# A change to a kernel

A Trainium2 kernel in Tile. Each change is traced through the code before it is run; then its result is given, and at the end why.

## The inputs

From the reference program:

~~~python
D_MODEL = 1024
BATCH = 1
SEQ = 256
DEPTH = 1
D_POOL = D_MODEL // 2
POOL_WINDOWS = (2, 4, 8, 16)
N_POOL_GROUPS = len(POOL_WINDOWS)
POOL_GROUP_DIM = D_POOL // N_POOL_GROUPS
V_HEAD_DIM = 64
N_HEADS = (D_MODEL // 2) // V_HEAD_DIM
D_ATTN = N_HEADS * V_HEAD_DIM
D_MIX = D_POOL + D_ATTN
QK_NOPE_DIM = 64
QK_ROPE_DIM = 32
QK_DIM = QK_NOPE_DIM + QK_ROPE_DIM
Q_LORA_RANK = D_MODEL // 4
KV_LORA_RANK = D_MODEL // 8
ROPE_THETA = 10000.0
Q_BLOCK = 128
D_IN_PROJ = D_POOL + Q_LORA_RANK + KV_LORA_RANK + QK_ROPE_DIM
N_EXPERTS = 32
TOP_K = 4
D_EXPERT = D_MODEL
SWIGLU_ALPHA = 1.702
SWIGLU_LIMIT = 7.0
MOE_BLOCK = 128
RMS_EPS = 1e-6
HEAD_DIM = 64
N_HEADS_2 = D_MODEL // HEAD_DIM
ML_HEADS = N_HEADS_2 // 4
FOX_HEADS = (N_HEADS_2 - ML_HEADS) // 2
MOBA_HEADS = N_HEADS_2 - ML_HEADS - FOX_HEADS
FOX_W = FOX_HEADS * HEAD_DIM
ML_W = ML_HEADS * HEAD_DIM
MOBA_W = MOBA_HEADS * HEAD_DIM
ML_CHUNK = 64
ML_CONV = 4
MOBA_BLOCK = 256
MOBA_TOPK = 3
ALIBI_MAX = 8.0
def setup_inputs(seed=0):
    out = dict(first_inputs(seed))
    for name, value in second_inputs(seed + 1).items():
        if name != "x":
            out[name + "_2"] = value
    return out
def setup_inputs(seed=0):
    import zlib
    import numpy as np
    out = dict(_drawn_inputs(seed))
    spreads = {}
    factors = {'b_gate_up': 8.0,
     'b_down': 8.0,
     'b_ada_2': 5.238,
     'norm1_g_2': 8.0,
     'norm2_g_2': 8.0,
     'fox_f_bias_2': 8.0,
     'fox_q_g_2': 8.0,
     'fox_k_g_2': 8.0,
     'ml_conv_b_2': 64.0,
     'ml_i_bias_2': 64.0,
     'ml_f_bias_2': 8.0,
     'ml_h_g_2': 53.041,
     'moba_q_g_2': 8.0,
     'moba_k_g_2': 8.0}
    for name, (base, spread) in spreads.items():
        noise = np.random.default_rng([zlib.crc32(name.encode()), seed]).standard_normal(out[name].shape)
        drawn = base * np.exp(spread * noise) if base else spread * noise
        out[name] = __import__('jax').numpy.asarray(drawn.astype(out[name].dtype))
    for name, factor in factors.items():
        out[name] = (out[name] * factor).astype(out[name].dtype)
    return out
~~~

## The kernel

This version passes the check below. Parts that the changes do not touch are left out, as marked.

~~~python
import math
from contextlib import contextmanager
import numpy as np
import concourse.bass as bass
import concourse.tile as tile
from concourse import mybir
from concourse._compat import with_exitstack
F32 = mybir.dt.float32
F32R = mybir.dt.float32r
BF = mybir.dt.bfloat16
I32 = mybir.dt.int32
U32 = mybir.dt.uint32
AF = mybir.ActivationFunctionType
OP = mybir.AluOpType
AX = mybir.AxisListType
PSUM = bass.MemoryType.PSUM
P = 128
T = 256
NT = 2
D = 1024
KD = 8
E = 32
CAP = 64
GRP = 4
OVF = 20
NH = 8
FOX, ML, MOBA = 6, 4, 6
FF = 2816
EPS = 1e-6
NEG = -1.0e30
# ... lines 31 to 41 stand in the diff
        ("g_final", 8), ("pool_scale", 4), ("b_pool", 4))
ROWS = ("b_router", "fox_f_bias_2", "ml_i_bias_2", "ml_f_bias_2")
COLS = {}
NVEC = 0
# ... lines 46 to 51 stand in the diff
    for name, n in VECS:
        v = arrays.pop(name).reshape(-1)
        if v.size == 64:
            v = np.concatenate([v, v])
        cols.append(v.reshape(n, P).T)
    rows = np.concatenate([arrays.pop(name).reshape(1, -1) for name in ROWS], axis=1)
    cols.append(np.repeat(rows, P, axis=0))
    cols.append(np.ascontiguousarray(arrays.pop("positions").reshape(NT, P).T).view(np.float32))
    arrays["vecs"] = np.ascontiguousarray(np.concatenate(cols, axis=1))
    arrays["w_router"] = np.ascontiguousarray(arrays["w_router"].reshape(KD, P, E).transpose(1, 0, 2))
    bias = arrays["b_gate_up"].reshape(E, 2, 2, 512).transpose(2, 0, 1, 3)
    arrays["bias"] = np.ascontiguousarray(np.repeat(bias[:, None], 2, axis=1).reshape(P, 2, 512))
    def block(name, k, nk, o, n):
# ... lines 65 to 76 stand in the diff
    return arrays
def specs():
    out = []
    def add(key, *src):
        out.append((key, src))
# ... lines 82 to 93 left out
    for g in HEAD:
        if g == "pool":
            add("w_pool", "w_pool", 0, 4, 0, P)
        elif g == "ada":
            ada(1)
        elif g < 2:
            add(("w_op", g), "w_out", 0, 4, g * 512, 512)
# ... lines 101 to 114 stand in the diff
            dn(e)
    off = {"fq": (0, 384), "fk": (384, 384), "fv": (768, 390), "mqk": (1158, 512), "mv": (1670, 256),
           "mo": (1926, 264), "bq": (2190, 384), "bk": (2574, 384), "bv": (2958, 384)}
    for g in PROJ:
        if isinstance(g, int):
# ... lines 120 to 134 left out
ADA = [(0, 2048, k, 1) for k in range(8)] + [(2048, 2048, k, 1) for k in range(8)] + [
    (4096, 1024, k, 2) for k in range(0, 8, 2)] + [(5120, 1024, k, 2) for k in range(0, 8, 2)]
# ... lines 137 to 143 stand in the diff
ASTEP = 2
QSTEP = (0, 1)
ADAT = (10, 11, 13, 15, 15, 15, 16, 17, 18, 20, 20, 20, 20)
F1 = 2
HT = 3
# ... lines 149 to 171 stand in the diff
        n = len(bb.instructions)
        yield
        last = {}
        info = mybir.DependencyInfo(mybir.DependencyClass.NoSync, mybir.DependencyReason.DATA)
        for i in bb.instructions[n:]:
            if i.engine in engines:
                if i.engine in last:
                    self.tc.add_manual_dep(i, last[i.engine], info, reason="ordered")
                last[i.engine] = i.name
    def nm(self, s):
        self.uid += 1
        return f"{s}_{self.uid}"
    def tl(self, pool, shape, tag, bufs=1, dt=F32):
        return pool.tile(shape, dt, name=self.nm(tag), tag=tag, bufs=bufs)
    def acc(self):
        return self.ps.tile([P, 512], F32, name=self.nm("acc"), tag="acc", bufs=4)
    def tr(self):
        return self.ps.tile([P, 512], F32, name=self.nm("tr"), tag="tr", bufs=4)
# ... lines 190 to 211 stand in the diff
                self.slots.remove(g)
            self.held_by[key] = got
            v = self.granule(got[0], len(got))[:shape[0], :n]
            if len(shape) == 3:
                v = v.rearrange("p (a b) -> p a b", a=shape[1])
# ... lines 217 to 225 stand in the diff
        if tag == "c":
            return self.ringp.tile([P, RING_W], dt, name=self.nm("cols"), tag=f"cols{i % 2}", bufs=1)
        return self.granule((SPL if tag == "s" else BIG)[i % (3 if tag == "s" else 2)])
    def big(self, shape, dt, tag="b"):
        n = 1
        for d in shape[1:]:
            n *= d
# ... lines 233 to 245 stand in the diff
        self.slots += self.held_by.pop(key)
        self.pump()
# ... lines 248 to 254 left out
    def mm(self, out, l, r, start, stop):
        self.nc.tensor.matmul(out, lhsT=l, rhs=r, start=start, stop=stop, skip_group_check=True)
# ... lines 257 to 262 left out
    def split(self, w, pool=None, gain=None, pin=False):
        nc = self.nc
        hi, lo = self.halves(w, self.pair() if pool is None else None, pool)
        if gain is None:
            i = nc.scalar.copy(hi, w)
            j = nc.vector.tensor_tensor(lo, w, hi, op=OP.subtract)
            if pin:
                self.tc.keep_in_program_order(i)
                self.tc.keep_in_program_order(j)
# ... lines 272 to 276 left out
    def halves(self, w, t, pool=None):
# ... lines 278 to 280 left out
        if pool is None:
            hi, lo = t[:, :n], t[:, RING_W // 2:RING_W // 2 + n]
# ... lines 283 to 317 left out
    def meansq(self, dst, src, n, scratch):
        self.nc.scalar.activation(scratch, src, AF.Square, bias=0.0, scale=1.0 / math.sqrt(n), accum_out=dst)
    def warm(self, n):
        p = self.tr()
        for i in range(n):
            self.nc.tensor.transpose(p[:, :P], self.ident, self.ident)
    def rows_T(self, src, nk, k0, tt, hi, lo):
        nc = self.nc
        for g in range(0, nk, 4):
            p = self.tr()
            for j in range(4):
                nc.tensor.transpose(p[:, j * P:(j + 1) * P], src[:, (g + j) * P:(g + j + 1) * P], self.ident)
            t = p.rearrange("p (a b) -> p a b", a=4)
            dh, dl = (d[:, k0 + g:k0 + g + 4, tt * P:(tt + 1) * P] for d in (hi, lo))
            nc.scalar.copy(dh, t)
            nc.vector.tensor_tensor(dl, t, dh, op=OP.subtract)
    def plan_loads(self):
        a, at = self.a, 0
        for key, src in specs():
            if src[0] == "moe":
                _, e, i, k, n = src
# ... lines 339 to 346 stand in the diff
                at += P * nk * n
                if nk == 1 and key == "w_kv_b" or (key[0] == "ada" and nk == 1):
                    w, shape = w.rearrange("(p b) -> p b", p=P), [P, n]
                    if key[0] == "ada":
# ... lines 351 to 353 left out
                self.plan(key, w, shape)
    def constants(self):
# ... lines 356 to 359 left out
        self.x = c.tile([P, NT, D], F32, name="x")
        xs = a["x"].rearrange("b (t p) d -> p (b t) d", p=P)
        for tt in range(NT):
            self.tc.keep_in_program_order(nc.sync.dma_start(self.x[:, tt, :], xs[:, tt, :]))
# ... lines 364 to 368 left out
        self.ident = c.tile([P, P], F32, name="ident")
        nc.gpsimd.memset(self.ident, 1.0)
        nc.gpsimd.affine_select(self.ident, self.ident, pattern=[[1, P]], compare_op=OP.is_equal, fill=0.0, base=0,
# ... lines 372 to 396 left out
    def constants3(self):
# ... lines 398 to 401 left out
        for q in range(4):
            r = slice(32 * q, 32 * q + 32)
            nc.gpsimd.tensor_copy(self.selb[r, q // 2, :], self.ident[r, r])
    def rope_tables(self, hp):
# ... lines 406 to 410 left out
        for i in range(16):
            g.tensor_scalar(ang[:, :, i], pf, float(np.float32(10000.0) ** np.float32(-i / 16.0)), None, op0=OP.mult)
# ... lines 413 to 441 left out
    def rope(self, hp, dst, src, tt, heads):
# ... lines 443 to 446 left out
        x1, x2 = src[:, :, 0:16], src[:, :, 16:32]
# ... lines 448 to 454 left out
    def attention(self, pool, n, scores, bias_of, val, scale, finish, bank, point, columns=False):
        nc = self.nc
        for h in range(0, n, 2):
# ... lines 458 to 479 left out
            for i in range(2):
                p = self.tr()
                for j in range(3):
                    nc.tensor.transpose(p[:, j * P:(j + 1) * P], s[:, i, j * P:(j + 1) * P], self.ident)
# ... lines 484 to 500 left out
            point(h, 2)
            finish(h, p[:, :T].rearrange("p (t h d) -> p t h d", t=2, h=2), r[:, :, :, None].to_broadcast([P, 2, 2, 64]))
# ... lines 503 to 509 stand in the diff
            scr = tl(hp, [P, D], "scr", 1, BF)
            self.route_tiles(hp)
# ... lines 512 to 516 left out
            wr = lambda k: self.split(self.chunk(("w_r", min(k, 4)))[:, k % 4 * (k > 3):][:, :2], hp, ga(k))
            ws = []
            with self.ordered(ET.Activation, ET.DVE, ET.PE):
# ... lines 520 to 523 left out
                for tt in range(NT):
                    self.meansq(ms[:, tt:tt + 1], self.x[:, tt, :], D, scr)
# ... lines 526 to 537 left out
            for k in range(0, KD, 2):
# ... lines 539 to 542 left out
                if k != 4:
                    self.release(("w_r", min(k, 4)))
# ... lines 545 to 555 left out
            for tt in range(NT):
# ... lines 557 to 561 left out
                for j in range(3):
                    nc.tensor.transpose(p[:, j * P:(j + 1) * P], lat[:, j * P:(j + 1) * P], self.ident)
# ... lines 564 to 570 left out
            wq = self.chunk("w_q_b")
            qT = self.big([96, NH, T], F32, "c")
            kT = self.big([96, NH, T], F32, "c")
            for tt in range(NT):
# ... lines 575 to 583 left out
                for h in range(0, NH, 4):
                    p = self.tr()
                    for j in range(4):
                        nc.tensor.transpose(p[:96, j * P:(j + 1) * P], q[:, h + j, :], self.ident)
                    nc.scalar.copy(qT[:, h:h + 4, tt * P:(tt + 1) * P], p[:96].rearrange("p (a b) -> p a b", a=4))
            self.release("w_q_b")
            wkv = self.chunk("w_kv_b").rearrange("p (h d) -> p h d", h=NH)
# ... lines 591 to 593 left out
            for tt in range(NT):
                nc.tensor.transpose(p[:96, tt * P:(tt + 1) * P], krz[:, tt, :], self.ident)
# ... lines 596 to 607 left out
            self.release("w_kv_b")
# ... lines 609 to 619 left out
            def flush():
                while late:
                    i, ya = late.pop()
                    q = self.tr()
                    for tt in range(NT):
                        nc.tensor.transpose(q[:, tt * P:(tt + 1) * P], ya[:, tt, :], self.ident)
# ... lines 626 to 629 left out
            def wsplit(k, n):
                if k < 4:
                    return self.split(self.chunk(("w_op", n))[:, k:k + 2, :], hp, self.vcol("g_out_pool", k, 2))
                w = self.chunk(("w_out", k))[:, :, n * 512:(n + 1) * 512]
# ... lines 634 to 645 left out
            def fill():
# ... lines 647 to 649 left out
                for n in range(2):
# ... lines 651 to 655 left out
                    self.release(("w_op", n))
# ... lines 657 to 661 left out
            def between(h, c):
# ... lines 663 to 669 left out
                if i == 3:
# ... lines 671 to 675 left out
                    self.release(("w_out", 4))
# ... lines 677 to 689 left out
            self.release(("w_out", 6))
            self.route(hp)
    def pool_setup(self, hp):
        nc, tl, a = self.nc, self.tl, self.a
# ... lines 694 to 700 left out
        for g, w in enumerate((2, 4, 8, 16)):
# ... lines 702 to 707 left out
            g_.tensor_tensor(mg[:, g, 144:272], mg[:, g, 0:P], self.ident, op=OP.subtract)
# ... lines 709 to 711 left out
            g_.tensor_tensor(mg[:, g, 0:P], mg[:, g, 0:P], self.ident, op=OP.subtract)
    def pool_in(self, hp, H, rx, gain):
        nc, tl = self.nc, self.tl
        pu = [self.acc(), self.acc()]
        for k in range(0, KD, 2):
            w = self.split(self.chunk(("w_u", k - k % 4))[:, k % 4:k % 4 + 2, :], hp, gain(k))
# ... lines 718 to 723 left out
        for tt in range(NT):
            nc.scalar.activation(u[:, tt, :], pu[tt], AF.Copy, scale=rx[:, tt:tt + 1])
        return u
    def pool_out(self, hp, u, Mh, Ml, ms):
        nc, tl, mg = self.nc, self.tl, self.mg
        w = self.chunk("w_pool")
# ... lines 730 to 749 left out
        self.release("w_pool")
        p = self.tr()
        for tt in range(NT):
# ... lines 753 to 767 left out
    def ada_step(self, n):
        nc = self.nc
        for i in range(self.adan, self.adan + n):
            o, m, k, nk = ADA[i]
            first, last = i in GRPS, i + 1 in GRPS
            w = self.chunk(("ada", i)).rearrange("p a (b c) -> p (a b) c", c=512)
            if MODE[i] == "d":
                for j in range(4):
# ... lines 776 to 780 left out
                    self.tc.keep_in_program_order(ins)
                if not first:
                    self.release(self.aacc[0])
                self.aacc = ("ada", i), w
                if not last:
# ... lines 786 to 789 left out
            if self.aacc and (last or MODE[i] == "p"):
# ... lines 791 to 795 left out
            for x, (key, w, cs) in enumerate(pieces):
                for j in range(4):
                    ins = nc.tensor.matmul(self.adap[32 * j:32 * j + 32, :], lhsT=cs[j].to_broadcast([P, 32]), rhs=w[:, j],
                                           start=self.adas, stop=last and x == len(pieces) - 1, skip_group_check=True,
                                           tile_position=(0, 32 * j))
                    if j == 0:
                        self.tc.keep_in_program_order(ins)
                self.adas = False
                self.release(key)
            if last:
# ... lines 806 to 809 left out
    def ada_finish(self, o, m):
# ... lines 811 to 813 left out
        for i in range(4):
            nc.tensor.transpose(p[:, i * P:(i + 1) * P], self.mr[:, i * P:(i + 1) * P], self.ident)
# ... lines 816 to 831 left out
    def rowbc(self, dst, colsl, scale=1.0):
        nc = self.nc
        for n in range(2):
            p = self.tr()
            for j in range(4):
                k = n * 4 + j
                self.mm(p[:, j * P:(j + 1) * P], colsl[:, k:k + 1].to_broadcast([P, P]), self.ident, True, True)
            nc.scalar.activation(dst[:, n * 512:(n + 1) * 512], p, AF.Copy, scale=scale)
    def route_tiles(self, hp):
        tl = self.tl
# ... lines 842 to 847 left out
    def route_setup(self, hp):
        c, tl = self.const, self.tl
        self.hh = self.big([P, NT, D], F32R, "c")
        self.hl = self.big([P, NT, D], F32R, "c")
        self.hT.append(tl(hp, [P, 1024], "wh", 3).rearrange("p (a b) -> p a b", a=4))
        self.lp = self.tr()
        self.G, self.rk, self.sel = (c.tile([P, NT, E], F32, name=n) for n in ("G", "rk", "sel"))
        self.rf = c.tile([P, NT], F32, name="rf")
    def route_part(self, tt, n, scr):
# ... lines 857 to 860 left out
        for j in range(4):
            nc.tensor.transpose(p[:, j * P:(j + 1) * P], x[:, j * P:(j + 1) * P], self.ident)
        self.meansq(self.hs[:, tt, n:n + 1], x, D, scr[:, sl])
# ... lines 864 to 869 left out
    def route_split(self, tt, n):
# ... lines 871 to 874 left out
        lo = nc.vector.tensor_tensor(self.hl[:, tt, sl], x, self.hh[:, tt, sl], op=OP.subtract)
        if n:
            self.tc.keep_in_program_order(hi)
            self.tc.keep_in_program_order(lo)
    def route(self, hp):
        nc, tl = self.nc, self.tl
        sel = self.sel
        lg, v8, i8, if8 = self.rt
        for tt in range(NT):
# ... lines 884 to 904 left out
    def gate_values(self, mp):
        nc, sel = self.nc, self.sel
        lg, v8 = self.rt[:2]
        ex = self.tl(mp, [P, NT, E], "ex")
        nv = self.tl(mp, [P, NT], "nv")
        gs = self.tl(mp, [P, NT], "gs")
        keep = self.tc.keep_in_program_order
        keep(nc.vector.tensor_scalar(nv, v8[:, :, 0], -1.0, None, op0=OP.mult))
        for tt in range(NT):
            keep(nc.scalar.activation(ex[:, tt, :], lg[:, tt, :], AF.Exp, bias=nv[:, tt:tt + 1], scale=1.0))
        for tt in range(NT):
# ... lines 916 to 918 left out
        for tt in range(NT):
            nc.vector.tensor_scalar(self.G[:, tt, :], ex[:, tt, :], gs[:, tt:tt + 1], None, op0=OP.mult)
    def counts(self, mp):
        nc = self.nc
        p = self.tr()
        for tt in range(NT):
            self.mm(p[:, 0:E], self.ones, self.sel[:, tt, :], tt == 0, tt == 1)
        cm = self.tl(mp, [P, 1], "cm")
        nc.vector.tensor_reduce(out=cm, in_=p[:, 0:E], axis=AX.X, op=OP.max)
        self.cmax = mp.tile([P, 1], I32, name="cmax")
        nc.vector.tensor_copy(self.cmax, cm)
        self.cnt = mp.tile([P, E], I32, name="cnt")
        nc.vector.tensor_copy(self.cnt, p[:, 0:E])
        self.Go = mp.tile([P, NT, E], F32, name="Go")
# ... lines 933 to 938 stand in the diff
            xg, ST, pend = {}, {}, {}
            PM = {}
            acts, turned = {}, {}
            def select(g):
                e0 = g * GRP
                Pm = tl(mp, [P, NT, GRP, CAP], "Pm", 1, F32R)
                for tt in range(NT):
                    nc.vector.tensor_tensor(Pm[:, tt], self.rk[:, tt, e0:e0 + GRP][:, :, None].to_broadcast([P, GRP, CAP]),
                                            self.iota_c[:, None, :].to_broadcast([P, GRP, CAP]), op=OP.is_equal)
                PM[g] = Pm
            def scale(g):
                rg = tl(mp, [P, GRP * CAP], "rg")
# ... lines 951 to 956 left out
            def part(g, p, k, i):
                src = (self.hh, self.hl)[i]
                for j in range(2):
                    for tt in range(NT):
                        self.mm(p[:, j * 256:(j + 1) * 256], src[:, tt, (k + j) * P:(k + j + 1) * P],
                                PM[g][:, tt].rearrange("p a b -> p (a b)"), i + j + tt == 0, i == 1 and tt == 1)
            def evac(g, p, k, rg):
                x = tl(mp, [P, 2, GRP * CAP], "xg", 4)
# ... lines 965 to 973 left out
            def gather_first():
# ... lines 975 to 983 left out
                self.gate_values(mp)
            def scat_T(g):
                s_ = tl(mp, [P, GRP, T], "ST", 1, F32R)
                for e in range(0, GRP, 2):
                    p = self.tr()
                    for j in range(2):
                        for tt in range(NT):
                            for s in range(2):
                                self.mm(p[64 * s:64 * s + 64, j * T + tt * P:j * T + (tt + 1) * P],
                                        PM[g][:, tt, e + j].bitcast(F32), self.ident, True, True)
                    nc.vector.tensor_copy(s_[:, e:e + 2, :], p.rearrange("p (a b) -> p a b", a=2))
                ST[g] = s_
            def gate_up(e, rg, hooks):
                g, i = divmod(e, GRP)
                pg, pu = self.acc(), self.acc()
                sb = tl(mp, [P, 2, CAP], "sb", 2, F32R)
                nc.gpsimd.tensor_copy(sb, self.selb[:, :, e:e + 1].to_broadcast([P, 2, CAP]))
# ... lines 1001 to 1014 stand in the diff
                        hooks[k]()
                acts[e] = self.swiglu(mp, pg, pu)
            def turn(e):
                act = acts.pop(e)
                p = self.tr()
                for j in range(4):
                    nc.tensor.transpose(p[:, j * P:(j + 1) * P], act[:, j * P:(j + 1) * P], self.ident)
                aT = turned[e] = tl(mp, [P, 4, P], "aT", 1)
                nc.scalar.activation(aT.rearrange("p a b -> p (a b)"), p, AF.Copy, scale=0.5)
                if e == E - 1:
                    self.tc.keep_in_program_order(self.table(6))
# ... lines 1026 to 1039 stand in the diff
                j = nc.vector.tensor_tensor(yl, pd, yh, op=OP.subtract)
                if e == E - 1:
# ... lines 1042 to 1048 stand in the diff
                    for w, hi, lo in self.pre:
                        keep(nc.scalar.copy(hi, w))
                pend[e] = yh, yl
            def scatter(e):
                g, i = divmod(e, GRP)
                ys = pend.pop(e)
                for tt in range(NT):
                    for s in range(2):
                        p = self.tr()
                        for j in range(2):
                            ins = nc.tensor.matmul(p, lhsT=ST[g][64 * s:64 * s + 64, i, tt * P:(tt + 1) * P],
                                                   rhs=ys[j][64 * s:64 * s + 64, :], start=j == 0, stop=j == 1)
                            self.tc.keep_in_program_order(ins)
                        d = self.x[:, tt, s * 512:(s + 1) * 512]
# ... lines 1063 to 1083 stand in the diff
                hooks = {}
                if e - 2 in pend:
# ... lines 1086 to 1092 left out
                if e == 0:
                    self.counts(mp)
                    self.late_constants()
# ... lines 1096 to 1101 stand in the diff
                    rg = scale(e // GRP + 1)
                if e in (OVF, E - 1):
                    turn(e)
                    scatter(e - 1)
                    if e // GRP not in ST:
                        scat_T(e // GRP)
# ... lines 1108 to 1115 stand in the diff
            self.y = self.granule(YAT).rearrange("p (a b) -> p a b", a=NT)
            self.s = self.const.tile([P, NT, 4], F32, name="sz")
            scr = tl(mp, [P, D], "sg", 1, BF)
            def sums(tt, h):
# ... lines 1120 to 1122 left out
                if tt and h:
                    nc.vector.tensor_tensor_reduce(out=scr[:, sl], in0=x[:, tt, sl], in1=x[:, tt, sl], scale=1.0 / D,
                                                   scalar=0.0, op0=OP.mult, op1=OP.add, accum_out=s[:, h:h + 1])
                else:
                    self.meansq(s[:, h:h + 1], x[:, tt, sl], D, scr[:, sl])
                self.meansq(s[:, 2 + h:3 + h], y[:, tt, sl], D, scr[:, sl])
# ... lines 1129 to 1132 left out
    def swiglu(self, mp, pg, pu):
        nc = self.nc
        gc = mp.tile([P, 512], F32, name=self.nm("gc"), tag="gc", bufs=1)
        sg = mp.tile([P, 512], F32, name=self.nm("sg"), tag="sg", bufs=1)
        uc = mp.tile([P, 512], F32, name=self.nm("uc"), tag="uc", bufs=1)
# ... lines 1138 to 1143 left out
    def overflow(self, mp, room):
        nc, tc, a = self.nc, self.tc, self.a
        wm = a["moe"]
        bg = a["b_gate_up"].rearrange("l e n -> (l e) n")
        def piece(src):
            w = mp.tile([P, 512], F32, name=self.nm("ow"), tag="Pm", bufs=1)
            nc.gpsimd.dma_start(w, src)
            return w
        def expert(e, tt, hT):
            pd = [self.acc(), self.acc()]
            for n in range(2):
                ps = [self.acc(), self.acc()]
# ... lines 1156 to 1163 stand in the diff
                    c = i * 1024 + n * 512
                    b = room[:, 1024 + 512 * i:1536 + 512 * i]
                    nc.gpsimd.dma_start(b, bg[e:e + 1, c:c + 512].to_broadcast([P, 512]))
                    nc.vector.tensor_tensor(b, ps[i], b, op=OP.add)
                    gu.append(b)
                act = self.swiglu(mp, gu[0], gu[1])
                p = self.tr()
                for j in range(4):
                    nc.tensor.transpose(p[:, j * P:(j + 1) * P], act[:, j * P:(j + 1) * P], self.ident)
                aT = mp.tile([P, 4, P], F32, name=self.nm("oT"), tag="aT", bufs=1)
# ... lines 1174 to 1181 stand in the diff
                nc.vector.scalar_tensor_tensor(d, pd[i], self.Go[:, tt, e:e + 1], d, op0=OP.mult, op1=OP.add)
        eng = [mybir.EngineType.PE, mybir.EngineType.Activation, mybir.EngineType.DVE, mybir.EngineType.Pool]
        m = nc.values_load(self.cmax[0:1, 0:1], engines=eng, min_val=0, max_val=T)
        with tc.If(m > CAP):
            for tt in range(NT):
                hT = room[:, :1024].rearrange("p (a b) -> p a b", a=KD)
                for g in range(0, KD, 4):
# ... lines 1189 to 1193 left out
                    for j in range(4):
                        nc.tensor.transpose(p[:, j * P:(j + 1) * P], h[:, j * P:(j + 1) * P], self.ident)
# ... lines 1196 to 1211 left out
    def row_scale(self, bp, r):
        nc = self.nc
        p = self.tr()
        for tt in range(NT):
            i = nc.tensor.matmul(p[:, tt * P:(tt + 1) * P], lhsT=r[:, tt:tt + 1].to_broadcast([P, P]), rhs=self.ident,
                                 start=True, stop=True)
            self.tc.keep_in_program_order(i)
# ... lines 1219 to 1221 left out
    def columns(self, x):
        ps = []
        for k in range(0, KD, 2):
            p = self.acc().rearrange("p (a b) -> p a b", a=2)
            for j in range(2):
                for tt in range(NT):
                    self.nc.tensor.transpose(p[:, j, tt * P:(tt + 1) * P], x[:, tt, (k + j) * P:(k + j + 1) * P], self.ident)
# ... lines 1229 to 1241 left out
    def block2(self):
        nc, x, tl = self.nc, self.x, self.tl
        with self.tc.tile_pool(name="bp", bufs=1, reuse_waits="tile") as bp:
# ... lines 1245 to 1255 left out
            low = lambda w, hi, lo: self.tc.keep_in_program_order(nc.vector.tensor_tensor(lo, w, hi, op=OP.subtract))
# ... lines 1257 to 1265 left out
            def rescale():
                for tt in range(NT):
                    i = nc.scalar.activation(x[:, tt, :], y[:, tt, :], AF.Copy, scale=r1[:, tt:tt + 1])
                    self.tc.keep_in_program_order(i)
            g2 = self.tl(bp, [P, D], "g2")
# ... lines 1271 to 1276 left out
            scr = tl(bp, [P, D], "scr", 1, BF)
            s = tl(bp, [P, NT, 2], "vy")
            v = tl(bp, [P, NT], "vx")
            for tt in range(NT):
                for h in range(2):
                    self.meansq(s[:, tt, h:h + 1], x[:, tt, h * 512:(h + 1) * 512], D, scr[:, :512])
# ... lines 1283 to 1289 left out
    def mixer(self, bp, Xh, Xl, g2, rescale):
        nc, x = self.nc, self.x
        def tl(shape, tag, bufs=1, dt=F32):
            return self.tl(bp, shape, tag, bufs, dt)
        def proj(name, n, p):
            for h in range(2):
                w = self.chunk((name, h))
                for q in range(2):
# ... lines 1298 to 1303 left out
                    if q:
                        self.release((name, h))
                    yield
        def xs(name, n):
            p = [self.acc(), self.acc()]
            for _ in proj(name, n, p):
                pass
            return p
        def take(gen, n):
            for _ in range(n):
                next(gen, None)
        def heads(p, out, gain):
# ... lines 1316 to 1325 left out
            def transposed():
                for tt in range(NT):
                    q = self.tr()
                    for j in range(3):
                        nc.tensor.transpose(q[:, j * P:(j + 1) * P], sq[:, tt, j * P:(j + 1) * P], self.ident)
# ... lines 1331 to 1338 left out
        def to_Y(k, y, gain=None):
            p = self.tr()
            for tt in range(NT):
                nc.tensor.transpose(p[:, tt * P:(tt + 1) * P], y[:, tt, :], self.ident)
# ... lines 1343 to 1353 left out
        fv = tl([P, NT, 384], "v")
# ... lines 1355 to 1357 left out
        def p_fv():
            p = xs("fv", 390)
            for tt in range(NT):
                nc.scalar.copy(fv[:, tt, :], p[tt][:, :384])
# ... lines 1362 to 1526 left out
        def fill2():
            t = None
            for name, dst, gain in (("bq", qT1, self.qg[:, 1:2]), ("bk", kT1, None), ("bv", None, None)):
                p = [self.acc(), self.acc()]
                for i, _ in enumerate(proj(name, 384, p)):
# ... lines 1532 to 1539 left out
        def slopes(n):
            if not al:
                al.append(tl([P, MOBA, T], "al"))
            for h in range(n, n + 2):
                i = nc.vector.scalar_tensor_tensor(al[0][:, h, :], self.dist, 2.0 ** (-8.0 * (h + 1) / MOBA), self.mask,
                                                   op0=OP.mult, op1=OP.add)
                self.tc.keep_in_program_order(i)
        def wo():
            po = [[self.acc(), self.acc()], [self.acc(), self.acc()]]
            ws = {}
            def prepare(k):
                ws[k] = self.split(self.chunk(("wo2", k - k % 2))[:, k % 2, :])
            def early(q):
                w = self.chunk(("fg", 0))
                self.pre.append(self.split(w[:, 4 * q:4 * q + 4, :], pin=True))
            def part(k, tt, n, last):
                l = (Yh[:, k, tt * P:(tt + 1) * P], Yl[:, k, tt * P:(tt + 1) * P])
                self.mm3(po[tt][n], l, [t[:, n * 512:(n + 1) * 512] for t in ws[k]], k == 0, last)
            def add(tt, n):
                d = self.x[:, tt, n * 512:(n + 1) * 512]
                t = tl([P, 512], "sq", 2)
                keep = self.tc.keep_in_program_order
                keep(nc.vector.tensor_tensor(t, po[tt][n], self.g1[0][:, n * 512:(n + 1) * 512], op=OP.mult))
                keep(nc.vector.tensor_tensor(d, t, d, op=OP.add))
            self.pre = []
            prepare(0)
            for k in range(KD - 2):
                prepare(k + 1)
                for n in range(2):
                    for tt in range(NT):
                        part(k, tt, n, False)
                    if n and k % 2:
                        self.release(("wo2", k - 1))
# ... lines 1573 to 1582 left out
            self.release(("wo2", KD - 2))
# ... lines 1584 to 1586 left out
        self.kept.add(YAT)
        self.pump()
        def ada():
            self.ada_to(next(self.adat))
            if self.adan >= 16 and not self.g1:
                self.g1.append(tl([P, D], "q4", 3))
# ... lines 1593 to 1640 left out
        self.tc.keep_in_program_order(self.table(6))
        flush()
        take(f3, 20)
    def ffn(self, bp, Xh, Xl, g2):
# ... lines 1645 to 1648 left out
        def up(b):
            ps = [self.tr(), self.tr()]
            for q in range(2):
                for i, key in enumerate((("fg", b), ("fu", b))):
                    w = self.chunk(key)
# ... lines 1654 to 1662 left out
            self.release(("fg", b))
            self.release(("fu", b))
# ... lines 1665 to 1675 left out
        def down(b):
            w = self.chunk(("fd", b))
# ... lines 1678 to 1686 left out
            self.release(("fd", b))
# ... lines 1688 to 1695 left out
        for tt in range(NT):
# ... lines 1697 to 1702 left out
                nc.sync.dma_start(self.out[0, tt * P:(tt + 1) * P, sl], d)
@with_exitstack
# ... lines 1705 to 1711 stand in the diff
    n.block2()
_OUTS = [((1, 256, 1024), "float32")]
def kernel(**inputs):
# ... lines 1715 to 1720 left out
    arrays, args = {}, {}
    for name, a in pack(inputs).items():
        arrays[f"in_{name}_dram"] = a
        args[name] = nc.dram_tensor(f"in_{name}_dram", a.shape, _mybir.dt.from_np(a.dtype), kind="ExternalInput").ap()
# ... lines 1725 to 1728 left out
    r = _run(nc, [arrays], core_ids=[0])
    return r.results[0]["out_0_dram"]
~~~

## The check

Each version is built for the chip and then run in the instruction-level simulator with its race detector on. The run must end, and the outputs must be finite and agree with the reference within bounds. A version can fail by a data race, a semaphore race, a deadlock, NaN or inf, wrong values, a read of memory that it has not written, or a refusal by the build. The simulator fills memory that was never written with NaN and refuses most reads of bytes that still belong to an earlier tile. Tile gives a tile its slot at its first write; tiles of one tag take their slots in the order in which the code first writes them, while other ready work may be reordered; a deadlock over slots is found when the kernel is built. The race detector takes semaphore waits and drains, with what follows from them, as order. Queue order serves between TensorE's matmuls and transposes, except in the row-tile case below; on another engine it does not order a compute instruction's write after an earlier compute instruction's read, whatever the distance. It also counts as data races, when nothing orders them, two engines on one PSUM bank and 32-partition quadrant, reads included; two matmuls from different row tiles of one tiling mode into one bank and quadrant; and two Pool instructions in which different Q7 cores both read or both write the same 16 partitions, the cores being counted from each operand's start partition. A wait on an engine's compute instruction covers its earlier compute instructions. Most reads of SBUF or PSUM bytes last written under another tensor's name are refused, padding included.

## Change 1, to the kernel above

~~~diff
--- before.py
+++ after.py
@@ -31,11 +31,12 @@
 MAGIC = 12582912.0
 TWO_PI = 2.0 * math.pi
 RING_W = 2048
-KEPT = (0, 1, 2, 3, 4, 5, 8)
-SPL = (6, 7, 12)
+KEPT = (0, 1, 2, 3, 6, 7, 4)
+SPL = (8, 9, 12)
 BIG = (10, 11)
-YAT = 9
-EXTRA = (16, 17, 18, 19, 20, 21) + BIG + (14, 15)
+YAT = 5
+FIRST = (0, 1, 2, 3, 6, 7, 8, 9, 4, 5, 12)
+EXTRA = (16, 17, 18, 19) + BIG + (22, 23, 20, 21)
 VECS = (("g_attn_norm", 8), ("g_q_a", 2), ("g_kv_a", 1), ("g_out_pool", 4), ("g_out_attn", 4), ("g_ffn_norm", 8),
         ("norm1_g_2", 8), ("norm2_g_2", 8), ("ml_conv_w_2", 16), ("ml_conv_b_2", 4), ("c_2", 8), ("ml_h_g_2", 2),
         ("b_ada_2", 48), ("fox_q_g_2", 1), ("fox_k_g_2", 1), ("moba_q_g_2", 1), ("moba_k_g_2", 1),
@@ -46,6 +47,10 @@
 for _n, _c in VECS:
     COLS[_n] = NVEC
     NVEC += _c
+def GU(e):
+    return 2 if e < 2 else 4
+def DN(e):
+    return 4 if e == 0 else 2 if e == E - 1 else KD
 def pack(inputs):
     arrays = {k: np.ascontiguousarray(v) for k, v in inputs.items()}
     cols = []
@@ -65,12 +70,13 @@
         w = arrays[name]
         w = w.reshape(-1, P, w.shape[-1])
         return w[k:k + nk, :, o:o + n].transpose(1, 0, 2)
-    moe = np.empty((E, 6, P, 2 * RING_W), np.float32)
-    wg, wd = arrays["w_gate_up"].reshape(E, 4, 2, P, 2 * D), arrays["w_down"].reshape(E, 2, 4, P, D)
-    moe[:, :4] = wg.transpose(0, 1, 3, 2, 4).reshape(E, 4, P, 4 * D)
-    moe[:, 4:] = wd.transpose(0, 1, 3, 2, 4).reshape(E, 2, P, 4 * D)
-    rest = [block(*src).reshape(-1) for _, src in specs() if len(src) == 5 and src[0] != "moe"]
-    for name in {src[0] for _, src in specs() if len(src) == 5 and src[0] != "moe"} | {"w_gate_up", "w_down"}:
+    moe = np.empty((E, 3, P, 4 * RING_W), np.float32)
+    wg, wd = arrays["w_gate_up"].reshape(E, 2, 4, P, 2 * D), arrays["w_down"].reshape(E, KD, P, D)
+    moe[:, :2] = wg.transpose(0, 1, 3, 2, 4).reshape(E, 2, P, 8 * D)
+    moe[:, 2] = wd.transpose(0, 2, 1, 3).reshape(E, P, 8 * D)
+    arrays["b_down"] = arrays["b_down"].reshape(E, 4, 256).transpose(1, 0, 2).reshape(P, 256)
+    rest = [block(*src).reshape(-1) for _, src in specs() if src[0] != "moe"]
+    for name in {src[0] for _, src in specs() if src[0] != "moe"} | {"w_gate_up", "w_down"}:
         arrays.pop(name, None)
     arrays["moe"] = moe
     arrays["rest"] = np.concatenate(rest)
@@ -101,14 +107,11 @@
         else:
             add(("w_out", g), "w_out", g, 2, 0, 1024)
     def dn(e):
-        n = 2 if e == E - 1 else 4
-        for k in range(0, KD, n):
-            add(("dn", e, k), "moe", e, 4 + k // 4, k % 4, n)
+        for k in range(0, KD, DN(e)):
+            add(("dn", e, k), "moe", e, 2, k, DN(e))
     for e in range(E):
-        for k in range(0, KD, 2):
-            add(("gu", e, k), "moe", e, k // 2, 0, 2)
-            if (e, k) == BD_AT:
-                add(("bd",), "b_down")
+        for k in range(0, KD, GU(e)):
+            add(("gu", e, k), "moe", e, k // 4, k % 4, GU(e))
         if e and e != OVF + 1:
             dn(e - 1)
         if e in (OVF, E - 1):
@@ -137,7 +140,7 @@
 HEAD = ('ada', 'ada', 'ada', 'pool', 'ada', 'ada', 'ada', 'ada', 'ada', 0, 1, 4, 6)
 W_R = ((0, 2), (2, 2), (4, 4))
 WARM = (14, 24)
-BD_AT = (9, 6)
+BD_AT = (2, 9)
 MODE = "ddddpppp" "pppppppp" "ddpp" "pppp"
 GRPS = (0, 8, 16, 20, 24)
 STEPS = (3, 2, 0, 0)
@@ -149,23 +152,21 @@
 W1 = (2, 0, 1, 1, 1, 1, 0, 0, 0)
 W2 = (1, 1, 1, 1, 1, 1, 2, 2, 1, 1, 2, 1)
 W3 = (2, 1, 2, 0, 1, 2, 2, 1, 2)
-LAST = ('gu', 31, 4)
+LAST = (('dn', 31, 0), ('fv', 0))
 SCAT_AT, TURN_AT = 1, 5
 class Net:
     def __init__(self, ctx, tc, a, out):
-        self.tc, self.nc, self.a, self.out = tc, tc.nc, a, out
+        self.ctx, self.tc, self.nc, self.a, self.out = ctx, tc, tc.nc, a, out
         self.const = ctx.enter_context(tc.tile_pool(name="const", bufs=1))
         self.ringp = ctx.enter_context(tc.tile_pool(name="ring", bufs=1))
         self.uid = 0
-        self.space = [None] * 7
-        self.phase(F32, 0, 1, 2, 3, 4)
-        self.phase(F32R, 5)
-        self.slots, self.held_by = sorted(KEPT + SPL + (YAT,)), {}
+        self.space = [self.ringp.tile([P, RING_W * 4], F32, name=f"ring{i}") for i in range(2)] + [None, None]
+        self.slots, self.held_by = list(FIRST), {}
         self.kept = set(KEPT)
         self.turn = {"s": 0, "b": 0, "c": 0}
         self.ps = ctx.enter_context(tc.tile_pool(name="ps", bufs=4, space=PSUM))
         self.loads, self.tiles = [], {}
-        self.issued = 0
+        self.issued, self.top = 0, 8
     @contextmanager
     def ordered(self, *engines):
         bb = self.nc.cur_bb.bb
@@ -190,22 +191,26 @@
     def plan(self, key, src, shape):
         self.loads.append((key, src, shape))
     def pick(self, n):
-        free = [g for g in self.slots if self.issued < self.last or g in self.kept]
-        if n == 1:
-            return free[:1]
+        last = self.issued >= self.last
+        free = [g for g in self.slots if n == 1 or g < self.top]
+        free = [g for g in free if g in self.kept or not last or (self.issued < self.rest and g not in SPL + BIG)]
         for i, g in enumerate(free):
-            if g ^ 1 in free[:i]:
-                return [g & ~1, g | 1]
+            run = [g // n * n + j for j in range(n)]
+            if all(j in free[:i + 1] for j in run):
+                return run
         return []
     def granule(self, g, n=1):
-        return self.space[g // 2][:, g % 2 * RING_W:(g % 2 + n) * RING_W]
+        t = self.space[g // 4]
+        if isinstance(t, list):
+            t, g = t[g % 4 // 2], g % 2
+        return t[:, g % 4 * RING_W:(g % 4 + n) * RING_W]
     def pump(self, upto=None):
         while self.issued < (upto or len(self.loads)):
             key, src, shape = self.loads[self.issued]
             n = 1
             for s in shape[1:]:
                 n *= s
-            got = self.pick(1 if n <= RING_W else 2)
+            got = self.pick(-(-n // RING_W))
             if not got:
                 return
             for g in got:
@@ -217,9 +222,6 @@
             self.tc.keep_in_program_order(self.nc.sync.dma_start(v, src))
             self.tiles[key] = v
             self.issued += 1
-    def phase(self, dt, *which):
-        for i in which:
-            self.space[i] = self.ringp.tile([P, RING_W * 2], dt, name=self.nm("ring"), tag=f"ring{i}", bufs=1)
     def next_of(self, tag, dt=F32R):
         i = self.turn[tag]
         self.turn[tag] = i + 1
@@ -233,13 +235,16 @@
         t = self.next_of(tag, dt)[:shape[0], :n]
         return t.rearrange("p (a b) -> p a b", a=shape[1])
     def deepen(self, ep):
-        self.phase(F32, 5)
+        self.delta(F32)
         self.slots.remove(12)
-        self.space += [ep.tile([P, 2 * RING_W], F32, name=f"extra{i}") for i in range(4)]
+        self.top = 24
+        self.space[4:] = [ep.tile([P, 4 * RING_W], F32, name=f"extra{i}") for i in range(2)][::-1]
         self.slots += EXTRA
         self.pump()
+    def delta(self, dt):
+        self.space[2] = self.dp.tile([P, 4 * RING_W], dt, name=self.nm("delta"), tag="delta", bufs=1)
     def borrow(self, pool, dt):
-        self.space[6] = pool.tile([P, RING_W], dt, name=self.nm("ring"))
+        self.space[3] = pool.tile([P, RING_W], dt, name=self.nm("ring"))
     def chunk(self, key):
         return self.tiles[key]
     def release(self, key):
@@ -339,8 +344,6 @@
                 m = 2048 if key[0] == "gu" else 1024
                 w = a["moe"][e, i][:, k * m:(k + n) * m].rearrange("p (a b) -> p a b", a=n)
                 self.plan(key, w, [P, n, m])
-            elif len(src) == 1:
-                self.plan(key, a["b_down"].rearrange("l e n -> (l e) n"), [E, D])
             else:
                 _, _, nk, _, n = src
                 w = a["rest"][at:at + P * nk * n]
@@ -503,7 +506,9 @@
     def head(self):
         nc, c = self.nc, self.const
         tl = self.tl
-        with self.tc.tile_pool(name="hp", bufs=1, reuse_waits="tile") as hp:
+        with self.tc.tile_pool(name="dh", bufs=1, reuse_waits="tile") as dh, \
+                self.tc.tile_pool(name="hp", bufs=1, reuse_waits="tile") as hp:
+            self.space[2] = [dh.tile([P, 2 * RING_W], dt, name=n) for dt, n in ((F32, "dlow"), (F32R, "dbig"))]
             self.borrow(hp, F32)
             self.pump()
             self.ada_setup()
@@ -933,6 +938,7 @@
         nc.vector.scalar_tensor_tensor(self.Go, self.rk, float(CAP) + 0.5, self.G, op0=OP.is_gt, op1=OP.mult)
     def moe(self):
         nc, c, tl = self.nc, self.const, self.tl
+        self.dp = self.ctx.enter_context(self.tc.tile_pool(name="dp", bufs=1, reuse_waits="tile"))
         with self.tc.tile_pool(name="mp", bufs=1, reuse_waits="tile") as mp, \
                 self.tc.tile_pool(name="ep", bufs=1, side="right", reuse_waits="tile") as ep:
             self.deepen(ep)
@@ -1001,14 +1007,15 @@
                 for h, d in enumerate((pg, pu)):
                     self.mm(d, sb.rearrange("p a b -> p (a b)"), self.bgu[:, h, :], True, False)
                 for k in range(KD):
-                    w = self.chunk(("gu", e, k - k % 2))[:, k % 2]
+                    n = GU(e)
+                    w = self.chunk(("gu", e, k - k % n))[:, k % n]
                     for d, o in ((pg, 0), (pu, 1024)):
                         for s in range(2):
                             nc.tensor.matmul(d[64 * s:64 * s + 64, :], lhsT=xg[g, k - k % 2][:, k % 2, i * CAP:(i + 1) * CAP],
                                              rhs=w[:, o + s * 512:o + (s + 1) * 512], start=False, stop=k == KD - 1,
                                              skip_group_check=True)
-                    if k % 2:
-                        self.release(("gu", e, k - 1))
+                    if k % n == n - 1:
+                        self.release(("gu", e, k + 1 - n))
                     if rg is not None and k % 2:
                         gather(g + 1, rg, k - 1)
                     if k in hooks:
@@ -1026,14 +1033,14 @@
             def down(e):
                 aT = turned.pop(e)
                 pd = self.tr()
-                n = 2 if e == E - 1 else 4
+                n = DN(e)
                 for k in range(KD):
                     w = self.chunk(("dn", e, k - k % n))
                     for s in range(2):
                         nc.tensor.matmul(pd[64 * s:64 * s + 64, :], lhsT=aT[:, k % 4, (k // 4) * 64:(k // 4) * 64 + 64],
                                          rhs=w[:, k % n, s * 512:(s + 1) * 512], start=k == 0, stop=k == KD - 1,
                                          skip_group_check=True)
-                    if k % n == n - 1 and (e, k) != (OVF, KD - 1):
+                    if k % n == n - 1 and e != OVF:
                         self.release(("dn", e, k + 1 - n))
                 yh, yl = tl(mp, [P, 512], "gc", 1, F32R), tl(mp, [P, 512], "uc", 1, F32R)
                 i = nc.scalar.copy(yh, pd)
@@ -1042,7 +1049,7 @@
                     keep = self.tc.keep_in_program_order
                     keep(i)
                     keep(j)
-                    self.phase(F32R, 3, 5)
+                    self.delta(F32R)
                     w = self.chunk(("fv", 0))
                     self.pre = [(w[:, 2 * q:2 * q + 2, :], *self.halves(w[:, 2 * q:2 * q + 2, :], self.pair("bs"[q])))
                                 for q in range(2)]
@@ -1063,21 +1070,26 @@
                         ins = nc.vector.scalar_tensor_tensor(d, p, self.G[:, tt, e:e + 1], d, op0=OP.mult, op1=OP.add)
                         if e == E - 1:
                             self.tc.keep_in_program_order(ins)
+            bd = tl(mp, [P, 256], "bd")
             def b_down():
-                GT = tl(mp, [E, T], "Pm")
+                GT = tl(mp, [P, T], "Pm")
                 p = self.tr()
                 for tt in range(NT):
-                    nc.tensor.transpose(p[:E, tt * P:(tt + 1) * P], self.G[:, tt, :], self.ident)
-                nc.vector.tensor_copy(GT, p[:E, :T])
+                    for q in range(4):
+                        nc.tensor.matmul(p[32 * q:32 * q + 32, tt * P:(tt + 1) * P], lhsT=self.G[:, tt, :], rhs=self.ident,
+                                         start=True, stop=True, skip_group_check=True, tile_position=(0, 32 * q))
+                nc.vector.tensor_copy(GT, p[:, :T])
                 for tt in range(NT):
                     for n in range(2):
                         p = self.tr()
-                        i = nc.tensor.matmul(p, lhsT=GT[:, tt * P:(tt + 1) * P], rhs=self.chunk(("bd",))[:, n * 512:(n + 1) * 512], start=True,
-                                             stop=True)
-                        self.tc.keep_in_program_order(i)
+                        for j in range(2):
+                            q = 2 * n + j
+                            i = nc.tensor.matmul(p[:, j * 256:(j + 1) * 256], lhsT=GT[32 * q:32 * q + 32, tt * P:(tt + 1) * P],
+                                                 rhs=bd[32 * q:32 * q + 32, :], start=True, stop=True, skip_group_check=True,
+                                                 tile_position=(32 * q, 0))
+                            self.tc.keep_in_program_order(i)
                         d = self.x[:, tt, n * 512:(n + 1) * 512]
                         nc.vector.tensor_tensor(d, p, d, op=OP.add)
-                self.release(("bd",))
             gather_first()
             rg = None
             for e in range(E):
@@ -1096,6 +1108,8 @@
                 if e % GRP == 1 and e // GRP not in ST:
                     scat_T(e // GRP)
                 if e == BD_AT[0]:
+                    self.tc.keep_in_program_order(nc.sync.dma_start(bd, self.a["b_down"]))
+                if e == BD_AT[1]:
                     b_down()
                 if e % GRP == GRP - 2 and e // GRP + 1 < E // GRP:
                     select(e // GRP + 1)
@@ -1108,8 +1122,8 @@
                     down(e)
                 if e == OVF:
                     scatter(e)
-                    self.overflow(mp, self.granule(self.held_by["dn", e, 4][0], 2))
-                    self.release(("dn", e, 4))
+                    self.overflow(mp, self.granule(self.held_by["dn", e, 0][0], 4))
+                    self.release(("dn", e, 0))
                 if e == E - 3:
                     self.gF = self.big([P, 1, D], F32, "c")[:, 0]
                     self.rowbc(self.gF, self.vcol("g_final", 0, KD))
@@ -1156,8 +1170,8 @@
                 for k in range(KD):
                     for i in range(2):
                         c = i * 1024 + n * 512
-                        o = k % 2 * 2048 + c
-                        w = piece(wm[e, k // 2, :, o:o + 512])
+                        o = k % 4 * 2048 + c
+                        w = piece(wm[e, k // 4, :, o:o + 512])
                         self.mm(ps[i], hT[:, k, :], w, k == 0, k == KD - 1)
                 gu = []
                 for i in range(2):
@@ -1174,8 +1188,8 @@
                 nc.scalar.activation(aT.rearrange("p a b -> p (a b)"), p, AF.Copy, scale=0.5)
                 for k in range(4):
                     for i in range(2):
-                        c = k * 1024 + i * 512
-                        w = piece(wm[e, 4 + n, :, c:c + 512])
+                        c = (4 * n + k) * 1024 + i * 512
+                        w = piece(wm[e, 2, :, c:c + 512])
                         self.mm(pd[i], aT[:, k, :], w, n + k == 0, n == 1 and k == 3)
             for i in range(2):
                 d = self.x[:, tt, i * 512:(i + 1) * 512]
@@ -1705,7 +1719,7 @@
 def build(ctx, tc, a, out):
     n = Net(ctx, tc, a, out)
     n.plan_loads()
-    n.last = [l[0] for l in n.loads].index(LAST)
+    n.last, n.rest = ([l[0] for l in n.loads].index(key) for key in LAST)
     n.constants()
     n.head()
     n.moe()
~~~

### Trace

1. The hunks, in order.
- Constants: `KEPT`, `SPL`, `YAT`, `EXTRA` are renumbered and `FIRST` is added. These are ring granule indices.
- `GU(e)` and `DN(e)` give k-blocks per expert load.
- `pack`: `moe` becomes `[E, 3, P, 8192]`, `b_down` becomes `[128, 256]`, and the `len(src) == 5` filter goes.
- `specs`: larger `gu` and `dn` loads, and the `bd` ring load is removed.
- `BD_AT = (2, 9)`, and `LAST` becomes two keys.
- `__init__`: two ring tiles of four granules, `self.top = 8`.
- `pick` takes aligned runs of n granules. `granule` indexes `g // 4`. `pump` uses the ceiling of n over `RING_W`. `phase` is removed.
- `deepen` and `delta`: tag `delta` in pool `dp`, two `extra` tiles of four granules. `borrow` writes `space[3]`.
- `plan_loads`: the `b_down` branch is removed.
- `head`: pool `dh` with `dlow` (F32) and `dbig` (F32R).
- `moe`: pool `dp`; `gate_up` and `down` index and release by `GU` and `DN`; `delta(F32R)` at the last expert.
- `b_down`: tile `bd`, four column-tiled matmuls per `tt`, then row-tiled matmuls into a `tr` bank.
- The `bd` DMA at e = 2, `b_down()` at e = 9.
- `overflow`: a four-granule `room`, new `wm` offsets.
- `build`: `n.last`, `n.rest`.

2. Does the `moe` packing match the loads? `wg` is `[E, 2, 4, P, 2048]`, transposed to `[E, 2, P, 4, 2048]`, so k-block k lies in slab `k // 4` at offset `k % 4 * 2048`. The spec passes `k // 4, k % 4, GU(e)` and the load reads `[:, k * m:(k + n) * m]`.
- e = 0, k = 6: slab 1, columns 4096:8192, blocks 6 and 7.
- e = 5, k = 4: slab 1, columns 0:8192, blocks 4 to 7.
- `dn`, slab 2, m = 1024: e = 0, k = 4 reads 4096:8192; e = 31, k = 6 reads 6144:8192; e = 7 reads 0:8192.
In `gate_up` with n = 4, k = 7 reads chunk 4, index 3, and releases `k + 1 - n` = 4. With n = 2, k = 1 releases 0. The `overflow` offsets `k % 4 * 2048 + c` and `(4 * n + k) * 1024 + i * 512` address the same layout. Every index agrees with the packed array.

3. Does the `bd` layout match its use? `reshape(E, 4, 256).transpose(1, 0, 2).reshape(P, 256)` puts expert e, columns 256q:256q+256, on partition 32q + e. The first matmuls compute `G[:, tt, :].T @ ident`, a `[32, 128]` block, on partitions 32q:32q+32, so `GT` holds G transposed four times. The second set with q = 2n + j produces columns 256q:256q+256, placed at `j * 256` of half n. That equals `x` columns 512n + 256j. The DMA at e = 2 writes all of `bd` under its own name, ahead of the read at e = 9; F32 to F32 on `nc.sync` needs no cast. The arithmetic is right.

4. Do the first matmuls of `b_down` collide? They carry `tile_position=(0, 32 * q)` and write `p[32 * q:32 * q + 32, tt * P:(tt + 1) * P]`. All contract over 128 rows, so they share row position 0 and differ in column tile and quadrant. The output start partition equals the column position, as the Trainium skill, "TensorE: Matmul & The Clock Gate", requires. Each has `start=True, stop=True`. The tt = 1 matmul clears written-bits in its quadrant but keeps the tt = 0 data, and nothing accumulates afterwards. `tensor_copy(GT, p[:, :T])` reads 256 written columns on 128 written partitions. Each matmul for a given tt owns a separate quadrant, and repeats on one quadrant come from the same row tile, where queue order serves.

5. Do the second matmuls collide? One `p = self.tr()` is taken per (tt, n), a `[128, 512]` F32 tile, which is one 2 KiB bank. The trips:
- tt = 0, n = 0, j = 0: q = 0, `tile_position=(0, 0)`, operands on partitions 0:32, output `p[:, 0:256]`.
- tt = 0, n = 0, j = 1: q = 1, `tile_position=(32, 0)`, operands on partitions 32:64, output `p[:, 256:512]`.
- tt = 1, n = 1, the last: positions (64, 0) and (96, 0), again into one bank.
`lhsT` is `[32, 128]`, so each output covers all 128 partitions and all four quadrants. Both matmuls have K = 32, the same tiling mode, and different row tiles. They are neighbours on TensorE.

6. Does anything order that pair? The column ranges 0:256 and 256:512 are disjoint, and between two matmuls Tile keeps queue order only. `self.tc.keep_in_program_order(i)` fixes the issue order on the queue only. No drain and no instruction of another engine stands between j = 0 and j = 1; the `tensor_tensor(d, p, d)` comes after both. The Trainium skill, "PSUM — Partial Sum Buffer", states that different row tiles may not access one bank at the same time, that software must synchronise them, and that such a pair raised the collision error on trn2 at four or more columns per matmul. The check excludes row tiles from queue order and counts this pair as a data race. The removed code used one matmul per bank. In `scatter`, the row tiles `64 * s` each take their own `self.tr()` inside the `s` loop, which `b_down` does not do for j. The race is present on all four (tt, n) trips, on every schedule, and first at e = 9.

7. Can `pick` run dry while the kernel is traced? In `head`, `top = 8` lets pairs come from granules 0 to 7, and singles from all of `FIRST`. After `deepen`, the slots are 0 to 11 and 16 to 23, five aligned quads. Expert 2's four-granule loads wait until experts 0 and 1 free whole quads. In steady state, expert e needs two `gu` quads and `dn` of e − 1 one quad. At `OVF`, `dn` 20 holds one quad until `self.release(("dn", e, 0))`, and `n = 8` makes that the only key. From `('dn', 31, 0)`, a two-block load is 2048 elements, one granule, taken outside `SPL + BIG`. From `('fv', 0)` only `KEPT` serves: pairs (0,1), (2,3), (6,7) and single 4. `YAT = 5` stays out until `self.kept.add(YAT)`. The release order in `head` and the position of `down` are left out, so the full schedule cannot be run; the printed counts leave enough quads.

8. Does `delta(F32R)` replace a tile still in use? Granules 8 to 11 may hold `gu` 31 or `dn` 30, both consumed before `down(31)` reaches `self.delta(F32R)`. `dn` 31 and `fv` were steered away from them by the `SPL + BIG` filter. `SPL` and `BIG` then resolve to the new F32R tile, with 12 in `space[3]`. In `head`, granule 8 maps to `dlow` columns 0:2048 and 10 to `dbig`. `deepen` replaces `space[2]` before its `pump`. A head load prefetched into 8 or 9 would be a single granule, and every expert load before the end needs two or four, so `top = 8` bars that.

9. Is there space? Before: six ring tiles of 16 KiB, 96 KiB, plus 64 KiB of extras. After: 64 KiB of ring, 32 KiB in `dh` or `dp`, and 64 KiB of extras. The sums are equal. `bd` adds 1 KiB per partition. `GT` at 1 KiB fits tag `Pm`, sized by the 2 KiB `Pm` tile. The remaining pools are left out, so the total cannot be formed.

10. Weighing. Steps 2 to 4 and 8 close on the printed lines. A refusal for space (step 9) or a missing chunk (step 7) would come earlier, at the build, but neither is shown by the printed code and both remain only possible. The pair of step 6 is certain: two K = 32 matmuls from row tiles 0 and 32 write one bank and the same quadrants with queue order alone. The forecast is a data race reported in `b_down` at e = 9.

Verdict before the run: it fails with a data race (chance of passing: 7 in 100).

### Result

The version failed with a data race.

~~~text
PsumBankConflict: PSUM bank conflict (core 0): PE WRITE(tr_395_2394) and the earlier PE WRITE(tr_395_2394) both use PSUM bank 3, partitions 0-31, and nothing orders them: the earlier instruction is PE instruction #1193 and engine PE is only synchronized with PE instructions through #1191. PSUM collision: two Tensor Engine matmuls from different row tiles (stationary operands at SBUF partitions 0 and 32, tiling mode 32x128) write the same PSUM bank quadrant (partitions 0-127 and 0-127) without ordering. The PE array runs different row tiles of one tiling mode concurrently; on trn2 this is NRT error 1004 (PSUM_COLLISION) at 4 or more fp32 columns per matmul and silently wrong sums at 1-2 columns.
Prior Instruction I-2395 :  PE Matmult wait:S[DVE_49]>=340 out=[dt.float32@tr_395_2394_set:[[512, 128], [1, 256]]] in=[dt.float32@bd_207_1246_set:[[256, 32], [1, 256]], dt.float32@Pm_393_2383_set:[[256, 32], [1, 128]]] start_tensor_calc=True stop_tensor_calc=True tile_size=(32, 128) tile_position=(0, 0) 
Current Instruction I-2396 :  PE Matmult out=[dt.float32@tr_395_2394_set+256:[[512, 128], [1, 256]]] in=[dt.float32@bd_207_1246_set+8192:[[256, 32], [1, 256]], dt.float32@Pm_393_2383_set+8192:[[256, 32], [1, 128]]] start_tensor_calc=True stop_tensor_calc=True tile_size=(32, 128) tile_position=(32, 0)  update:S[PE_49]+=3
~~~

## Trying a fix

Steps 5 and 6 found it. I-2395 and I-2396 are the j = 0 and j = 1 matmuls, stationary at SBUF partitions 0 and 32. Both write tile tr_395_2394 in bank 3, offsets 0 and 256, ordered only through PE instruction #1191.

~~~diff
--- before.py
+++ after.py
@@ -1082,13 +1082,13 @@
                 for tt in range(NT):
                     for n in range(2):
-                        p = self.tr()
                         for j in range(2):
                             q = 2 * n + j
-                            i = nc.tensor.matmul(p[:, j * 256:(j + 1) * 256], lhsT=GT[32 * q:32 * q + 32, tt * P:(tt + 1) * P],
+                            p = self.tr()
+                            i = nc.tensor.matmul(p[:, :256], lhsT=GT[32 * q:32 * q + 32, tt * P:(tt + 1) * P],
                                                  rhs=bd[32 * q:32 * q + 32, :], start=True, stop=True, skip_group_check=True,
                                                  tile_position=(32 * q, 0))
                             self.tc.keep_in_program_order(i)
-                        d = self.x[:, tt, n * 512:(n + 1) * 512]
-                        nc.vector.tensor_tensor(d, p, d, op=OP.add)
+                            d = self.x[:, tt, q * 256:(q + 1) * 256]
+                            nc.vector.tensor_tensor(d, p[:, :256], d, op=OP.add)
             gather_first()
             rg = None
~~~

Each row tile now writes its own `tr` bank, and a bank is reused only after the DVE add that read it. The columns stay 256q:256q+256. The second set takes eight `tr` tiles instead of four, over the same four slots, and no extra space. Each add needs only its own matmul, so no slot cycle is seen. The main risk is a later fault in the ring schedule that this race hid. Chance of passing: 84 in 100.

The patched version passed the check.

The pass confirms one `tr` tile per row tile as the cure; the patched version was not run on a chip. The four-way row split stays, and the patch adds no wait between the two row tiles of a pair. It costs one more add per pair of matmuls: eight adds of 256 columns replace four of 512. "Each add needs only its own matmul" is too narrow: the add also reads `d`, which earlier adds to `x` wrote. No other printed place needs the mend.

## Why change 1 failed

The deciding rule is in the Trainium skill, "PSUM — Partial Sum Buffer": different row tiles may not access one PSUM bank at once, and software must order them. Disjoint columns do not help. Before the change each bank of this sum took a single matmul, so no second row tile could meet it there.

A chip would be harmed: at 256 columns per matmul, above the four that the page and the message give, trn2 raises error 1004 (not run on a chip).

The trace in hindsight. Step 6 decided it, on the pairs listed in step 5. One reason in the trace is false: step 8 credits the `SPL + BIG` filter with steering `fv`, but that filter acts only while `self.issued < self.rest`, and `('fv', 0)` is the load at `self.rest`; `g in self.kept` steers it, as step 7 says. Step 8's conclusion stands, since `KEPT` holds none of granules 8 to 11. Steps 7 and 9 rested on left-out lines: the release order in `head`, the call site of `down` for the experts other than `OVF` and `E - 1`, the other pools. Step 8's "both consumed before `down(31)`" closes on printed lines: the call `down(e)` for `E - 1` stands behind `turn(e)` and `scatter(e - 1)`, which pop what `gate_up(31)` and `down(30)` left in `acts` and `pend`. The first run reached `b_down`, so the build had space and every chunk; the patched version differs only in the second matmul group and its adds and ran to the end, which settles steps 7 to 9 for the simulator. The runs showed no second fault.

To carry over. When matmuls use different row positions of one tiling mode, as the K = 32 matmuls here do, list which PSUM tile each writes: two row tiles in one bank and quadrant can collide even at disjoint columns unless a wait or a drain orders them. Taking the PSUM tile inside the loop over the row position, as the patch does, gives each its own PSUM tile: two live tiles never share a bank, and here a bank is reused only after the DVE add that read it.
